# A change to a kernel

A Trainium2 kernel in raw Bass. Each change is traced through the code before it is run; then its result is given, and at the end why.

## The inputs

From the reference program:

~~~python
D_MODEL = 1024
BATCH = 1
SEQ = 512
DEPTH = 1
RET_HEADS = D_MODEL // 256
RET_QK_DIM = D_MODEL
RET_V_DIM = 2 * D_MODEL
RET_HEAD_QK = RET_QK_DIM // RET_HEADS
RET_HEAD_V = RET_V_DIM // RET_HEADS
RET_CHUNK = 128
ROPE_BASE = 10000.0
GN_EPS = 1e-5
CONV_DIM = D_MODEL
CONV_WIDTH = 31
LN_EPS = 1e-5
RMS_EPS = 1e-6
IN_SPLITS = (RET_QK_DIM, RET_QK_DIM, RET_V_DIM, RET_V_DIM, CONV_DIM, CONV_DIM, CONV_DIM, D_MODEL, D_MODEL)
IN_WIDTH = sum(IN_SPLITS)
MEM_LEN = 256
EPS = 1e-6
HEAD_DIM = 64
ATTN_WIDTH = D_MODEL // 2
ATTN_Q_HEADS = ATTN_WIDTH // HEAD_DIM
ATTN_KV_HEADS = 2
ATTN_REP = ATTN_Q_HEADS // ATTN_KV_HEADS
KV_WIDTH = ATTN_KV_HEADS * HEAD_DIM
WINDOW = 128
ATTN_BLOCK = 128
SGU_WIDTH = D_MODEL - ATTN_WIDTH
SGU_GROUP_DIM = 64
SGU_GROUPS = SGU_WIDTH // SGU_GROUP_DIM
SGU_CHUNK = 128
IN_WIDTH_2 = ATTN_WIDTH + 2 * KV_WIDTH + 2 * SGU_WIDTH
X_HEADS = 4
X_HEAD_DIM = D_MODEL // X_HEADS
N_GROUPS = 4
EXPERTS_PER_GROUP = 8
TOP_K = 2
MOE_BLOCK = 256
def setup_inputs(seed=0):
    out = dict(first_inputs(seed))
    for name, value in second_inputs(seed + 1).items():
        if name != "x":
            out[name + "_2"] = value
    return out
def setup_inputs(seed=0):
    import zlib
    import numpy as np
    out = dict(_drawn_inputs(seed))
    spreads = {}
    factors = {'conv_b': 4.25,
     'conv_ln_g': 4.19,
     'conv_ln_b': 8.0,
     'post_norm_g': 3.744,
     'q_norm_2': 2.953,
     'attn_sinks_2': 4.419,
     'sgu_norm_2': 4.14,
     'out_norm_sgu_2': 2.86,
     'norm_cross_2': 6.414,
     'norm_mem_2': 5.247,
     'cq_norm_2': 5.503,
     'ck_norm_2': 5.935,
     'norm_ffn_2': 8.0}
    for name, (base, spread) in spreads.items():
        noise = np.random.default_rng([zlib.crc32(name.encode()), seed]).standard_normal(out[name].shape)
        drawn = base * np.exp(spread * noise) if base else spread * noise
        out[name] = __import__('jax').numpy.asarray(drawn.astype(out[name].dtype))
    for name, factor in factors.items():
        out[name] = (out[name] * factor).astype(out[name].dtype)
    return out
~~~

## The kernel

This version passes the check below. Parts that the changes do not touch are left out, as marked.

~~~python
from contextlib import ExitStack
import concourse.bass as bass
import numpy as np
from concourse import mybir
P = 128
S = 512
D = 1024
MT = S // P
KT = D // P
HEADS, HQK, HV = 4, 256, 512
TAPS = 31
WIN_COLS = (1024, 1024, 2048, 2048, 1024, 1024, 1024, 1024, 1024)
# ... lines 13 to 15 left out
AH, AD = 8, 64
XH, XD = 4, 256
GROUPS, PER_GROUP = 4, 8
EXPERTS, FF = GROUPS * PER_GROUP, 512
SLOTS = 64
MAX_BLOCKS = EXPERTS + (2 * S - 1) // SLOTS + 1
RMS_EPS, GN_EPS, LN_EPS = 1e-6, 1e-5, 1e-5
NEG = -1e30
# ... lines 24 to 33 left out
def const_table():
# ... lines 35 to 38 left out
    first = np.where(np.arange(2 * P)[None, :] >= P, band, NEG)
    parts = [
# ... lines 41 to 67 left out
class Stage:
# ... lines 69 to 72 left out
    def place(self, k):
        return self.places[k]
    def before(self, k, i=0):
        b = self.places[k]
        return i * self.per[b] + (self.base[b] + self.places[:k].count(b))
def stages(n, plan):
    base, out = [0] * n, {}
    for name, uses, steps in plan:
        out[name] = st = Stage(base, uses)
        base = [b + steps * p for b, p in zip(base, st.per)]
    return out
class Chain:
    def __init__(self, eng, sem):
        self.eng, self.sem, self.base, self.count = eng, sem, 0, 0
# ... lines 87 to 89 left out
    def wait(self, but=0):
        self.eng.wait_ge(self.sem, self.base + (self.count - but))
# ... lines 92 to 103 left out
def head_banks(h):
    first, second = head_groups(h)
# ... lines 106 to 109 left out
BANK_PLAN = [
    ("hT", KT, 1), ("columns", 1, 1), ("mod", (1,), 1), ("conv", [CONV_BANKS[(k + 1) % 6] for k in range(5 * KT)], 1), ("hq0", GROUP_A, 1),
    *[stage for h in range(HEADS) for stage in head_banks(h)],
    *[(f"mix{n}", GROUP_A + GROUP_B, 1) for n in range(2)], ("mix2", GROUP_A, 1), ("gate", GROUP_B[2:], 1), ("mix2b", GROUP_B, 1),
# ... lines 114 to 119 left out
    ("h3T", [4 + t % 4 for t in range(KT)], 1), ("route", 8, 1), ("moe0", (0,), 1), ("moe_first", 4, 1),
    ("moe", 6, 1),
]
CHUNK_PLAN = [
    ("ada", 4, 1), ("conv", [(k + 1) % 3 for k in range(3 * KT)], 1), ("hq0", (1,), 1), *[(f"head{h}", (2, 0, 1), 1) for h in range(HEADS - 1)],
    (f"head{HEADS - 1}", (2, 0), 1),
# ... lines 126 to 132 stand in the diff
    first, chunk_of, ends = {}, [], {}
    def stage(name, per_chunk, last):
        first[name] = len(chunk_of)
# ... lines 136 to 138 left out
        ends.update({first[name] + p: fill for p, fill in last.items()})
# ... lines 140 to 149 left out
    used = [sum(1 for p in range(g % 4, g + 1, 4) if p not in ends) for g in range(len(chunk_of))]
    return first, chunk_of, ends, used
PIECE, PIECE_CHUNK, PIECE_FILLS, PIECE_USES = dense_pieces()
POOL_TAPS = 9
ROWS = TAPS + 3 + 5 + 3
FFN_COL = TAPS + 7
# ... lines 156 to 162 stand in the diff
            return ctx.enter_context(nc.sbuf_tensor(name, shape, dt))
        def sem(name):
            return ctx.enter_context(nc.semaphore(name))
        ring = sb("ring", [P, 3, 4096])
        const = sb("const", [P, CONSTS["freq"][1]])
        cols = sb("cols", [P, KT, ROWS])
# ... lines 169 to 177 stand in the diff
            lo, hi = CONSTS[name]
            return const[0:parts, lo:hi]
        ident = cst("ident")
        taken = [0]
        def carve(shape, at=None):
            n = int(np.prod(shape))
            lo = taken[0] if at is None else at
            assert lo + n <= ARENA, (lo, n)
            if at is None:
                taken[0] = lo + n
            v = arena[:, lo:lo + n]
            if len(shape) == 2:
                v = v.rearrange("p (a b) -> p a b", a=shape[0])
            if len(shape) == 3:
                v = v.rearrange("p (a b c) -> p a b c", a=shape[0], b=shape[1])
            return v
# ... lines 194 to 286 left out
        counts_over = carve([EXPERTS, S // SLOTS - 1])
        place_e = carve([MT, EXPERTS])
        e_tmp = carve([2 * MT, EXPERTS])
        slot_oh = carve([2 * MT, SLOTS])
# ... lines 291 to 293 left out
        h3T = carve([KT, S], at=expert_free)
        xg = carve([D])
        sg_h, t_h, hid = carve([FF]), carve([FF]), carve([FF])
# ... lines 297 to 302 stand in the diff
        assert taken[0] <= ARENA - MT * D
        top_i = sb("top_i", [P, MT, 8], U32)
        dest_i = sb("dest_i", [P, 3, 2 * MT], I32)
        slot_tok = sb("slot_tok", [SLOTS, 64], U32)
        idx = sb("idx", [SLOTS, 1], U32)
        idx_out = sb("idx_out", [SLOTS, 1], U32)
# ... lines 309 to 313 left out
        ps = ctx.enter_context(nc.psum_tensor("ps", [P, 8, 512], F32))
        bank_filled = [sem(f"bank{b}_filled") for b in range(8)]
        bank_drained = [sem(f"bank{b}_drained") for b in range(8)]
        weights_landed = [sem(f"weights{s}_landed") for s in range(3)]
        weights_used = [sem(f"weights{s}_used") for s in range(3)]
# ... lines 319 to 321 left out
        act_own, dve_own, dve_moe = (sem(n) for n in ("act_own", "dve_own", "dve_moe"))
# ... lines 323 to 354 left out
        y_low_ready, y_sum_ready = sem("y_low_ready"), sem("y_sum_ready")
        idx_ready, xg_in, xgT_hi, sg_h_ready, hid_ready, hidT_hi, y_added, y_blk_free = (sem(n) for n in (
# ... lines 357 to 365 stand in the diff
        block_w_ready, slot_w_ready, idx_out_ready = sem("block_w_ready"), sem("slot_w_ready"), sem("idx_out_ready")
        settled = sem("settled")
# ... lines 368 to 395 left out
        def piece_released(eng, g):
            if g in PIECE_FILLS:
                stage, k = PIECE_FILLS[g]
                eng.wait_ge(bank_filled[banks[stage].place(k)], banks[stage].before(k) + 1)
            else:
                eng.wait_ge(piece_used[g % 4], PIECE_USES[g])
        block = ctx.enter_context(nc.Block())
        @block.sync
        def _(sp):
            def chunk(stage, j, halves, i=0):
                st = chunks[stage]
                s, n = st.place(j), st.before(j, i)
                if not (isinstance(n, int) and n == 0):
                    sp.wait_ge(weights_used[s], n)
                for dst, src in halves(ring[:, s, :]):
                    sp.dma_start(dst, src).then_inc(weights_landed[s], 16)
# ... lines 412 to 419 left out
            sp.dma_start(c_col, a["c"][0].rearrange("(p t) -> p t", t=KT)).then_inc(c_in, 16)
# ... lines 421 to 441 left out
            for h in range(HEADS):
                chunk(f"head{h}", 0, lambda r: pair(r, w_in[:, :, OFF_V + h * HV:OFF_V + (h + 1) * HV]))
                chunk(f"head{h}", 1, lambda r: pair(r, w_in[:, :, OFF_Z + h * HV:OFF_Z + (h + 1) * HV]))
                if h:
                    sp.wait_ge(decay_used, h * MT)
                sp.dma_start(decay, a["decay"][h]).then_inc(decay_in, 16)
# ... lines 448 to 450 left out
            def mix_chunk(j):
                src = (w_ret[:, 0:KT], w_ret[:, KT:], w_conv)[j // 2]
                stage, use = ("mix", j) if j < 3 else ("mix_rest", j - 3)
                chunk(stage, use, lambda r: pair(r, src[:, :, j % 2 * 512:(j % 2 + 1) * 512]))
            def mix_gates(j):
                if j:
                    sp.wait_ge(gates_used, j)
                sp.dma_start(gates, gates_dram[j % 2 * 4:j % 2 * 4 + 4, :, j // 2, :].rearrange("t p n -> p t n")).then_inc(gates_in, 16)
            for j in range(3):
                mix_chunk(j)
            sp.wait_ge(gates_stored, (KT + 1) * 16)
            sp.wait_ge(retT_ready, HEADS * 4)
# ... lines 463 to 466 left out
            sp.wait_ge(actT_ready, 3 * KT)
            sp.dma_start(post_g, a["post_norm_g"].partition_broadcast(P)).then_inc(rows_in, 16)
            sp.dma_start(bada[0:1, :], a["b_ada"][:, 2 * D:]).then_inc(rows_in, 16)
# ... lines 470 to 481 left out
            sp.wait_ge(actT_ready, 5 * KT)
            for dst, v in ((qn_row, "q_norm_2"), (kn_row, "k_norm_2"), (sgun_row, "sgu_norm_2"), (sink_row, "attn_sinks_2")):
                sp.dma_start(dst, row(a[v]).partition_broadcast(P)).then_inc(gains_in, 16)
            sp.wait_ge(weights_used[2], chunks["moe"].before(2))
            sp.dma_start(sgu_w, a["sgu_w_2"].rearrange("g i j -> i g j")).then_inc(sguw_in, 16)
            project("out2", tiles(a["w_out_2"]))
            sp.wait_ge(actT_ready, 6 * KT)
            sp.dma_start(mem, a["mem_2"][0].rearrange("(m p) d -> p m d", p=P)).then_inc(mem_in, 16)
            for dst, v in ((cqn_row, "cq_norm_2"), (ckn_row, "ck_norm_2")):
                sp.dma_start(dst, row(a[v]).partition_broadcast(P)).then_inc(mem_in, 16)
            sp.dma_start(ffn_row, row(a["norm_ffn_2"]).partition_broadcast(P)).then_inc(ffn_in, 16)
            sp.dma_start(wr[:, :, 0:GROUPS], tiles(a["w_router_group_2"])).then_inc(ffn_in, 16)
            for g in range(GROUPS):
                lo = 8 + g * PER_GROUP
                sp.dma_start(wr[:, :, lo:lo + PER_GROUP], tiles(a["w_router_expert_2"][g])).then_inc(ffn_in, 16)
# ... lines 497 to 528 stand in the diff
        @block.tensor
        def _(pe):
            def landed(stage, j, i=0):
                st = chunks[stage]
                pe.wait_ge(weights_landed[st.place(j)], (st.before(j, i) + 1) * 32)
                return ring[:, st.place(j), :]
            def bank(stage, k, i=0):
                st = banks[stage]
                n = st.before(k, i)
                if not (isinstance(n, int) and n == 0):
                    pe.wait_ge(bank_drained[st.place(k)], n)
                return ps[:, st.place(k), :]
            def filled(stage, k, last):
                last.then_inc(bank_filled[banks[stage].place(k)], 1)
            def product(o, lhs, rhs):
                for k, (l, r) in enumerate(zip(lhs, rhs)):
                    mm = pe.matmul(o, l, r, start=(k == 0), stop=(k == len(lhs) - 1))
                return mm
            def turn(stage, k, pieces, n=P, i=0):
                o = bank(stage, k, i)
                pe.nop().then_inc(settled, 1)
                for q, piece in enumerate(pieces):
                    rows = piece.shape[0]
                    f = int(np.prod(piece.shape[1:]))
                    mm = pe.transpose(o[0:f, q * n:q * n + rows], piece, ident[0:rows, 0:rows])
                filled(stage, k, mm)
            def project(stage, srcT, mtiles, widths, rows_wait=None):
                k = 0
                for j, n in enumerate(widths):
                    r = landed(stage, j)
                    w = r[:, 0:KT * n].rearrange("p (k n) -> p k n", k=KT)
                    for m in range(mtiles):
                        o = bank(stage, k)
                        mm = product(o[:, 0:n], [srcT[:, t, m * P:(m + 1) * P] for t in range(KT)],
                                     [w[:, t, :] for t in range(KT)])
                        mm.then_inc(bank_filled[banks[stage].place(k)], 1)
                        k += 1
            def split_product(o, lhs, rhs, start, stop):
                pe.matmul(o, lhs[1], rhs[0], start=start, stop=False)
                pe.matmul(o, lhs[0], rhs[1], start=False, stop=False)
                return pe.matmul(o, lhs[0], rhs[0], start=False, stop=stop)
            def hi_lo(v):
                return [v[:, h] for h in range(2)]
# ... lines 572 to 577 left out
            def split_project(stage, widths, g, first_bank=0, ready=None):
                k = first_bank
                for n in widths:
                    ks = 1024 // n
                    for q in range(KT // ks):
                        w = split(g).rearrange("p h (k n) -> p h k n", k=ks)
                        for m in range(MT):
                            o = bank(stage, k + m) if q == 0 else ps[:, banks[stage].place(k + m), :]
                            for c in range(ks):
# ... lines 587 to 589 left out
                                mm = split_product(o[:, 0:n], hi_lo(actT[:, :, t, m * P:(m + 1) * P]),
# ... lines 591 to 607 left out
            for g in range(4):
                pe.wait_ge(ada_ready, g + 1)
                for c in range(4):
                    mm = product(o[:, 4 * g + c:4 * g + c + 1], [ada_sum[:, 2 * g + q, c * P:(c + 1) * P] for q in range(2)],
# ... lines 612 to 617 left out
            first = [(bank("conv", n), conv_weights(n)) for n in range(2)]
            for t in range(KT):
                pe.wait_ge(actT_ready, t + 1)
                for n, (o, w) in enumerate(first):
                    mm = conv_step(o, w, t)
# ... lines 623 to 718 left out
            for gp in range(4):
                o = bank("sgu", gp).rearrange("p (a c d) -> p a c d", a=2, c=MT)
                for c in range(2):
                    g = 2 * gp + c
                    mm = pe.matmul(o[:, c], sgu_wT[:, g, :], g_tok[:, :, g * AD:(g + 1) * AD], start=True, stop=True)
                filled("sgu", gp, mm)
            for n in range(MT):
# ... lines 726 to 732 left out
                for hd in range(AH):
# ... lines 734 to 736 left out
                    for w in halves:
                        mm = pe.matmul(o[:, hd * AD:(hd + 1) * AD], pT[:, 2 * hd + w, :],
# ... lines 739 to 761 left out
            for m in range(MT):
                for hp in range(2):
                    o = bank("xs", 2 * m + hp).rearrange("p (a k) -> p a k", a=2)
                    for c in range(2):
                        hd = 2 * hp + c
                        mm = product(o[:, c, :], [xqT[:, 2 * hd + q, m * P:(m + 1) * P] for q in range(2)],
# ... lines 768 to 779 left out
            def logits(t):
                pe.wait_ge(h3T_ready if t % 2 else h3T_even, t // 2 + 1)
                for m in range(MT):
                    o = ps[:, banks["route"].place(m), :] if t else bank("route", m)
                    mm = pe.matmul(o[:, 0:LOGITS], h3T[:, t, m * P:(m + 1) * P], wr[:, t, :], start=(t == 0), stop=(t == KT - 1))
# ... lines 785 to 796 left out
            mm = product(o[:, MT * EXPERTS:(MT + 1) * EXPERTS], [cst("ones")], [oh_before[:, MT, :]])
            filled("route", 4, mm)
            o = bank("route", 6)[0:SLOTS, 0:64]
            for q in range(2 * MT):
                if q % MT == 0:
                    pe.wait_ge(slot_oh_ready, q // MT + 1)
                mm = pe.matmul(o, slot_oh[:, q, :], block_oh[:, q, :], start=q == 0, stop=q == 2 * MT - 1)
            filled("route", 6, mm)
            pe.wait_ge(plan_col_ready, 1)
            filled("route", 5, pe.transpose(bank("route", 5)[0:1, 0:P], plan_col, ident))
            def turn_slots(stage, k, rows, n, i=0):
                o = bank(stage, k, i)
                pe.nop().then_inc(settled, 1)
                for q in range(n):
                    mm = pe.transpose(o[:, q * SLOTS:(q + 1) * SLOTS], rows[0:SLOTS, :].rearrange("s (p t) -> s t p", t=n)[:, q, :],
                                      ident[0:SLOTS, 0:SLOTS])
                filled(stage, k, mm)
            pe.wait_ge(plan_ready, 2)
            steps = pe.snap(pe.value_load(n_steps[0:1, 0:1], min_val=EXPERTS - 1, max_val=MAX_BLOCKS - 1))
            pe.wait_ge(xg_in, 16)
            turn_slots("moe0", 0, xg, KT)
# ... lines 818 to 835 stand in the diff
                st = banks["moe"]
                ys = [bank("moe", 4 + g, c) for g in range(2)]
# ... lines 838 to 854 stand in the diff
                                       [block_w[:, q, :] for q in range(2 * MT)]))
            turn_hidden("moe_first", 0)
            with pe.Fori(0, steps) as r:
                up("moe", r + 1, r)
                down(r)
                turn_hidden("moe", r + 1, r)
            down(steps)
        @block.scalar
        def _(act):
            own = Chain(act, act_own)
            def full(stage, k, i=0):
                st = banks[stage]
                act.wait_ge(bank_filled[st.place(k)], st.before(k, i) + 1)
                return ps[:, st.place(k), :]
            def drained(stage, k, ins):
                ins.then_inc(bank_drained[banks[stage].place(k)], 1)
            def release(stage, j):
                act.nop().then_inc(weights_used[chunks[stage].place(j)], 1)
            split_to = [0]
            def ahead(upto):
                for g in range(split_to[0], upto):
                    stage, j, k, _ = PIECE_CHUNK[g]
                    st = chunks[stage]
                    if k == 0:
                        act.wait_ge(weights_landed[st.place(j)], (st.before(j) + 1) * 32)
                    if g >= 4:
                        piece_released(act, g - 4)
                    act.copy(parts[:, g % 4, 0, :], ring[:, st.place(j), k * 1024:(k + 1) * 1024]).then_inc(dense_hi, 1)
                split_to[0] = max(upto, split_to[0])
            sets = [0]
            def roots(src, dst, eps_col, scale=1.0):
                sets[0] += 1
                act.wait_ge(ms_ready, sets[0])
                act.activation(dst, src, ACT.Sqrt, bias=eps[:, eps_col:eps_col + 1], scale=scale).then_inc(rms_ready, 1)
# ... lines 889 to 892 left out
            for v in per_feature:
                act.dma_start(colrows[at:at + v.shape[0], :], v).then_inc(cols_in, 16)
# ... lines 895 to 1062 left out
            for k in range(16):
# ... lines 1064 to 1066 left out
                dst, n = ((q_tok, 512), (kv_tok, 256), (u_tok, 512), (g_tok, 512))[j]
# ... lines 1068 to 1076 left out
            for n in range(MT):
                act.wait_ge(smax_ready, n + 1)
                half = 16 * (n % 2)
# ... lines 1080 to 1130 left out
            for k in range(8):
                take("xpT", k, xpT[:, k, :], done=xpT_ready)
# ... lines 1133 to 1139 left out
            for t in range(1, KT, 2):
                own(act.activation(h3T[:, t, :], full("h3T", t), ACT.Copy, scale=cols[:, t, FFN_COL:FFN_COL + 1]))
                own.wait()
# ... lines 1143 to 1158 stand in the diff
            act.wait_ge(gate_in, 2)
            act.activation(dl, dl, ACT.Exp).then_inc(gate_ready, 1)
            act.wait_ge(plan_ready, 2)
            steps = act.snap(act.value_load(n_steps[0:1, 0:1], min_val=EXPERTS - 1, max_val=MAX_BLOCKS - 1))
            def high_hidden(stage, i=0):
# ... lines 1164 to 1204 stand in the diff
            own = Chain(dve, dve_own)
            def full(stage, k, i=0):
                st = banks[stage]
                dve.wait_ge(bank_filled[st.place(k)], st.before(k, i) + 1)
                return ps[:, st.place(k), :]
            def drained(stage, k, ins):
                ins.then_inc(bank_drained[banks[stage].place(k)], 1)
            def mean_squares(srcs, dst, junk, ready_n=None):
                for m, s in enumerate(srcs):
                    own(dve.tensor_tensor_reduce(out=junk, in0=s, in1=s, scale=1.0, scalar=0.0, op0=ALU.mult,
                                                 op1=ALU.add, accum_out=dst[:, m:m + 1]))
# ... lines 1216 to 1273 left out
            def weigh_rows(stage, j, dst):
                st = chunks[stage]
# ... lines 1276 to 1488 left out
                        own(dve.tensor_tensor(gate_post[:, g * 512:(g + 1) * 512], full("gate", g),
                                              post_g[:, g * 512:(g + 1) * 512], ALU.mult))
# ... lines 1491 to 1713 left out
                own(dve.scalar_tensor_tensor(out=lg[:, m, :], in0=full("route", m)[:, 0:LOGITS], scalar=st_r[:, m:m + 1],
                                             in1=no_group, op0=ALU.mult, op1=ALU.add))
# ... lines 1716 to 1782 left out
            drained("route", 4, dve.nop())
# ... lines 1784 to 1812 left out
            own(dve.tensor_scalar(slot_tok[:, :], full("route", 6)[0:SLOTS, 0:64], float(SKIPPED),
                                  cst("last_row")[0:SLOTS, :], ALU.add, ALU.min))
            own.wait()
            drained("route", 6, dve.nop())
            dve.nop().then_inc(slots_ready, 1)
            own(dve.tensor_copy(plan_row[:, :], full("route", 5)[0:1, 0:P]))
            own.wait()
            drained("route", 5, dve.nop())
# ... lines 1821 to 1830 stand in the diff
            own.wait()
            own(dve.tensor_tensor(tden, tden, gsum, ALU.mult))
# ... lines 1833 to 1838 left out
            own.wait()
            dve.nop().then_inc(block_w_ready, 1)
# ... lines 1841 to 1849 stand in the diff
                drained(stage, 3, dve.tensor_tensor(hidT[:, :, 1, :], o, hidT[:, :, 0, :].bitcast(F32), ALU.subtract))
            def add_rows(c):
                dve.wait_ge(y_blk_free, c + 1)
                dve.wait_ge(y_low_ready, (c + 1) * 2)
                for g in range(2):
                    moe(dve.tensor_tensor(y_blk[0:SLOTS, g * 512:(g + 1) * 512], full("moe", 4 + g, c)[0:SLOTS, :],
                                          y_low[0:SLOTS, g * 512:(g + 1) * 512], ALU.add))
                moe.wait()
                for g in range(2):
                    drained("moe", 4 + g, dve.nop())
# ... lines 1860 to 1906 stand in the diff
            moe.count = 0
# ... lines 1908 to 1914 stand in the diff
            own = Chain(pool, pool_own)
            split_to = [0]
            def lows(upto):
                for g in range(split_to[0], upto):
                    stage, j, k, last = PIECE_CHUNK[g]
                    st = chunks[stage]
                    pool.wait_ge(dense_hi, g + 1)
                    pool.tensor_tensor(parts[:, g % 4, 1, :], ring[:, st.place(j), k * 1024:(k + 1) * 1024],
                                       parts[:, g % 4, 0, :].bitcast(F32), ALU.subtract).then_inc(dense_split, 1)
                    if last:
                        pool.wait_ge(dense_split, g + 1)
                        pool.nop().then_inc(weights_used[st.place(j)], 1)
# ... lines 1927 to 1939 left out
            for i in range(KT):
                lows(5 * i + 7)
                taps(i, 2, 5)
                lows(5 * i + 8)
# ... lines 1944 to 1954 stand in the diff
            pool.wait_ge(slots_ready, 1)
            def gather(b):
                pool.tensor_copy(idx[:, :], slot_tok[:, bass.ds(b, 1)]).then_inc(idx_ready, 1)
                pool.wait_ge(idx_ready, b + 1)
                pool.nop().then_inc(settled, 1)
                pool.indirect_dma_start(xg[0:SLOTS, :], None, h3_rows, bass.IndirectOffsetOnAxis(ap=idx[:, 0:1], axis=0),
                                        bounds_check=S - 1, oob_is_err=False).then_inc(xg_in, 16)
            def add_to_out(c):
                pool.wait_ge(y_sum_ready, c + 1)
                pool.tensor_copy(idx_out[:, :], slot_tok[:, bass.ds(c, 1)]).then_inc(idx_out_ready, 1)
                pool.wait_ge(idx_out_ready, c + 1)
                pool.nop().then_inc(settled, 1)
                pool.indirect_dma_start(out[0], bass.IndirectOffsetOnAxis(ap=idx_out[:, 0:1], axis=0), y_blk[0:SLOTS, :], None,
                                        bounds_check=S - 1, oob_is_err=False, compute_op=ALU.add).then_inc(y_added, 16)
# ... lines 1969 to 1971 left out
            def turned(stage, i=0):
                st = banks[stage]
                pool.wait_ge(bank_filled[st.place(0)], st.before(0, i))
# ... lines 1975 to 1994 stand in the diff
            add_to_out(steps)
_INS = ["x", "c", "positions", "w_ada", "b_ada", "pre_norm_g", "w_in", "conv_w", "conv_b", "conv_ln_g", "conv_ln_b",
# ... lines 1997 to 2012 left out
~~~

## The check

Each version is built for the chip and then run in the instruction-level simulator with its race detector on. The run must end, and the outputs must be finite and agree with the reference within bounds. A version can fail by a data race, a semaphore race, a deadlock, NaN or inf, wrong values, a read of memory that it has not written, or a refusal by the build. The simulator fills memory that was never written with NaN and refuses most reads of bytes that still belong to an earlier tile.

## Change 1, to the kernel above

~~~diff
--- before.py
+++ after.py
@@ -126,7 +126,6 @@
     ("mix", (1, 2, 0), 1), ("gate", (1, 2), 1), ("mix_rest", (0, 1, 2), 1), ("out", 2, 1), ("in2", (2, 0, 1, 0), 1),
     ("out2", 2, 1), ("xk", 2, 1), ("xv", 2, 1), ("xq", 2, 1), ("xout", 2, 1), ("moe", 3, 1),
 ]
-MOE_PIECES = [("moe_first", 8, 1), ("moe", 12, 1)]
 def mix_use(n, k):
     return ("mix2b", k - 4) if n == 2 and k >= 4 else (f"mix{n}", k)
 def dense_pieces():
@@ -156,7 +155,7 @@
 LOGITS = 8 + EXPERTS
 BLOCK2_COLS = 5
 def build(nc, a, out):
-    banks, chunks, pieces = stages(8, BANK_PLAN), stages(3, CHUNK_PLAN), stages(4, MOE_PIECES)
+    banks, chunks = stages(8, BANK_PLAN), stages(3, CHUNK_PLAN)
     ctx = ExitStack()
     with ctx:
         def sb(name, shape, dt=F32):
@@ -169,9 +168,13 @@
         sgub = sb("sgub", [P, 8])
         act_parts = sb("act_parts", [P, 2 * KT * S], F32R)
         actT = act_parts[:, :].rearrange("p (h t n) -> p h t n", h=2, t=KT)
-        xgT = act_parts[:, 0:2 * KT * SLOTS].rearrange("p (h t n) -> p h t n", h=2, t=KT)
+        xgT = act_parts[:, 0:2 * KT * SLOTS].rearrange("p (t h n) -> p t h n", h=2, t=KT)
         hidT = act_parts[:, 2 * KT * SLOTS:2 * (KT + 4) * SLOTS].rearrange("p (t h n) -> p t h n", h=2, t=4)
         parts = sb("parts", [P, 4, 2, 1024], F32R)
+        more_parts = act_parts[:, 2048:8192].rearrange("p (s h n) -> p s h n", s=3, h=2)
+        def piece_parts(n):
+            s = (n - 4) % 7
+            return parts[:, s] if s < 4 else more_parts[:, s - 4]
         small = sb("small", [P, 512])
         arena = sb("arena", [P, ARENA])
         def cst(name, parts=P):
@@ -297,6 +300,8 @@
         y_blk = carve([D])
         taken[0] = expert_free + KT * S
         y_low = carve([D])
+        xg_whole = carve([KT, 2, SLOTS])
+        twice = carve([SLOTS])
         block_w = block_oh
         slot_w = carve([64])
         assert taken[0] <= MT * D + 10 * D + 2 * XD + D
@@ -357,9 +362,10 @@
             "idx_ready", "xg_in", "xgT_hi_ready", "sg_h_ready", "hid_ready", "hidT_hi_ready", "y_added", "y_blk_free"))
         half_landed = [sem(f"expert_half{n}_landed") for n in range(6)]
         piece_hi = sem("piece_hi_ready")
-        piece_split = [sem(f"piece{n}_split") for n in range(12)]
+        piece_split = {n: sem(f"piece{n}_split") for n in range(4, 12)}
+        w1_half_used = sem("w1_half_used")
         piece_used = [sem(f"parts{n}_used") for n in range(4)]
-        moe_used = [sem(f"moe_parts{n}_used") for n in range(3)]
+        up_used, down_used = sem("up_pieces_used"), sem("down_pieces_used")
         dense_split = sem("dense_pieces_split")
         pool_own, actT_hi, h3T_ready = sem("pool_own"), sem("actT_hi_ready"), sem("h3T_ready")
         conv_stored, conv_back = sem("conv_stored"), sem("conv_back")
@@ -497,32 +503,50 @@
             for stage, w in (("xk", "w_ck_2"), ("xv", "w_cv_2"), ("xq", "w_cq_2"), ("xout", "w_co_2")):
                 project(stage, tiles(a[w]))
             experts_w = [a[n].rearrange("e (p t) f -> e p (t f)", p=P) for n in ("w1_2", "w3_2", "w2_2")]
-            def expert_weights(j, expert, before=None):
+            def expert_half(j, n, expert):
                 src = experts_w[j][bass.ds(expert, 1)].rearrange("o p n -> p (o n)")
+                sp.dma_start(ring[:, j, n * 2048:(n + 1) * 2048],
+                             src[:, n * 2048:(n + 1) * 2048]).then_inc(half_landed[2 * j + n], 16)
+            def split_half(j, n, expert, blocks):
+                for c in range(2):
+                    sp.wait_ge(piece_split[4 * j + 2 * n + c], blocks)
+                sp.nop().then_inc(settled, 1)
+                expert_half(j, n, expert)
+            def w1_first(expert, blocks):
+                sp.wait_ge(w1_half_used, blocks)
+                sp.nop().then_inc(settled, 1)
+                expert_half(0, 0, expert)
+            def w1_second(expert, stage, i=0):
+                st = banks[stage]
+                sp.wait_ge(bank_filled[st.place(1)], st.before(1, i) + 1)
+                sp.nop().then_inc(settled, 1)
+                expert_half(0, 1, expert)
+            for j in (1, 0, 2):
+                sp.wait_ge(weights_used[j], chunks["moe"].before(j))
                 for n in range(2):
-                    dst, half = ring[:, j, n * 2048:(n + 1) * 2048], src[:, n * 2048:(n + 1) * 2048]
-                    for c in range(2):
-                        if before is not None:
-                            sp.wait_ge(piece_split[4 * j + 2 * n + c], before)
-                    sp.dma_start(dst, half).then_inc(half_landed[2 * j + n], 16)
-            for j in (2, 0, 1):
-                sp.wait_ge(weights_used[j], chunks["moe"].before(j))
-                expert_weights(j, 0)
+                    expert_half(j, n, 0)
             sp.wait_ge(row_ready, 3 * MT)
             sp.dma_start(h3_rows.rearrange("(m p) d -> p m d", p=P), h3_tok).then_inc(h3_stored, 16)
             sp.dma_start(out_v, x).then_inc(out_done, 16)
-            for j in range(2):
-                expert_weights(j, 1, 1)
+            w1_first(1, 1)
+            for n in range(2):
+                split_half(1, n, 1, 1)
+            w1_second(1, "moe_first")
             sp.wait_ge(plan_ready, 2)
             steps = sp.snap(sp.value_load(n_steps[0:1, 0:1], min_val=EXPERTS - 1, max_val=MAX_BLOCKS - 1))
             def planned(b):
                 return sp.snap(sp.value_load(plan_row[0:1, bass.ds(b, 1)], min_val=0, max_val=EXPERTS - 1))
             with sp.Fori(0, sp.snap(steps - 1)) as r:
                 e, e_before = planned(r + 2), planned(r + 1)
-                for j in range(2):
-                    expert_weights(j, e, r + 2)
-                expert_weights(2, e_before, r + 1)
-            expert_weights(2, planned(steps), steps)
+                w1_first(e, r + 2)
+                for n in range(2):
+                    split_half(1, n, e, r + 2)
+                w1_second(e, "moe", r)
+                for n in range(2):
+                    split_half(2, n, e_before, r + 1)
+            e = planned(steps)
+            for n in range(2):
+                split_half(2, n, e, steps)
             sp.wait_ge(out_done, 16)
             sp.wait_ge(y_added, steps * 16 + 16)
             sp.nop().then_inc(settled, 1)
@@ -818,18 +842,28 @@
             def up(stage, b, i=0):
                 st = banks[stage]
                 pe.wait_ge(bank_drained[st.place(0)], st.before(0, i))
-                for j in range(2):
-                    o = bank(stage, 1 + j, i)[0:SLOTS, :]
-                    for n in range(4):
-                        pe.wait_ge(piece_split[4 * j + n], b + 1)
-                        for c in range(2):
-                            t = 2 * n + c
-                            mm = split_product(o, hi_lo(xgT[:, :, t, :]), hi_lo(parts[:, n, :, c * 512:(c + 1) * 512]),
-                                               t == 0, t == KT - 1)
-                        if n == 3:
-                            filled(stage, 1 + j, mm)
-                        else:
-                            mm.then_inc(moe_used[n], 1)
+                o = bank(stage, 1, i)
+                for t in range(KT):
+                    if t % 4 == 0:
+                        pe.wait_ge(half_landed[t // 4], (b + 1) * 16)
+                    mm = pe.matmul(o, xg_whole[:, t].rearrange("p h s -> p (h s)"), ring[:, 0, t * 512:(t + 1) * 512],
+                                   start=t == 0, stop=t == KT - 1)
+                    if t == 3:
+                        mm.then_inc(w1_half_used, 1)
+                filled(stage, 1, mm)
+                o = bank(stage, 2, i)
+                for n in range(4, 8):
+                    pe.wait_ge(piece_split[n], b + 1)
+                    w = piece_parts(n)
+                    for c in range(2):
+                        t = 2 * (n - 4) + c
+                        rows = xgT[:, t].rearrange("p h s -> p (h s)")
+                        pe.matmul(o, rows, w[:, 0, c * 512:(c + 1) * 512], start=t == 0, stop=False)
+                        mm = pe.matmul(o, rows, w[:, 1, c * 512:(c + 1) * 512], start=False, stop=t == KT - 1)
+                    if n == 7:
+                        filled(stage, 2, mm)
+                    else:
+                        mm.then_inc(up_used, 1)
                 pe.wait_ge(xg_in, (b + 2) * 16)
                 turn_slots(stage, 0, xg, KT, i)
             def down(c):
@@ -838,17 +872,23 @@
                 pe.wait_ge(bank_drained[st.place(3)], st.before(3, c))
                 for n in range(4):
                     pe.wait_ge(piece_split[8 + n], c + 1)
+                    w = piece_parts(8 + n)
                     for g in range(2):
                         rows = hidT[:, n].rearrange("p h s -> p (h s)")
-                        pe.matmul(ys[g], rows, parts[:, n, 0, g * 512:(g + 1) * 512], start=n == 0, stop=False)
-                        mm = pe.matmul(ys[g], rows, parts[:, n, 1, g * 512:(g + 1) * 512], start=False, stop=n == 3)
+                        pe.matmul(ys[g], rows, w[:, 0, g * 512:(g + 1) * 512], start=n == 0, stop=False)
+                        mm = pe.matmul(ys[g], rows, w[:, 1, g * 512:(g + 1) * 512], start=False, stop=n == 3)
                         if n == 3:
                             filled("moe", 4 + g, mm)
                     if n < 3:
-                        mm.then_inc(moe_used[n], 1)
+                        mm.then_inc(down_used, 1)
             def turn_hidden(stage, b, i=0):
                 pe.wait_ge(hid_ready, b + 1)
-                turn_slots(stage, 3, hid, 4, i)
+                o = bank(stage, 3, i)
+                pe.nop().then_inc(settled, 1)
+                for q in range(4):
+                    mm = pe.matmul(o[:, q * SLOTS:(q + 1) * SLOTS], hid.rearrange("s (p t) -> s t p", t=4)[:, q, :],
+                                   twice, start=True, stop=True)
+                filled(stage, 3, mm)
             up("moe_first", 0)
             pe.wait_ge(block_w_ready, 1)
             filled("route", 7, product(bank("route", 7)[0:SLOTS, 0:64], [slot_oh[:, q, :] for q in range(2 * MT)],
@@ -1143,16 +1183,15 @@
                 drained("h3T", t, act.nop())
                 act.nop().then_inc(h3T_ready, 1)
             def high(n, block, used=None, ends=None):
-                j = n // 4
-                act.wait_ge(half_landed[2 * j + n % 4 // 2], (block + 1) * 16)
+                act.wait_ge(half_landed[2 * (n // 4) + n % 4 // 2], (block + 1) * 16)
                 if ends is not None:
                     full(*ends)
                 elif used is not None:
-                    act.wait_ge(moe_used[n % 4], used)
-                act.copy(parts[:, n % 4, 0, :], ring[:, j, n % 4 * 1024:(n % 4 + 1) * 1024]).then_inc(piece_hi, 1)
+                    act.wait_ge(down_used if n in (8, 9, 10) else up_used, used)
+                act.copy(piece_parts(n)[:, 0, :], ring[:, n // 4, n % 4 * 1024:(n % 4 + 1) * 1024]).then_inc(piece_hi, 1)
             for g in range(len(PIECE_CHUNK) - 4, len(PIECE_CHUNK)):
                 piece_released(act, g)
-            for n in range(4):
+            for n in range(4, 8):
                 high(n, 0)
             act.wait_ge(gate_in, 1)
             act.activation(gexp, gexp, ACT.Exp).then_inc(gate_ready, 1)
@@ -1164,41 +1203,44 @@
                 o = full(stage, 3, i)
                 act.copy(hidT[:, :, 0, :], o[:, 0:4 * SLOTS].rearrange("p (t n) -> p t n", t=4)).then_inc(hidT_hi, 1)
             def high_rows(stage, k, i=0):
-                act.copy(xgT[:, 0].rearrange("p t n -> p (t n)"), full(stage, k, i)).then_inc(xgT_hi, 1)
-            def up(stage, b, first, i=0, ends=None):
-                for n in range(first, first + 3):
-                    high(n, b, used=pieces[stage].before(n, i))
-                high(first + 3, b, ends=ends)
-                if first == 4:
-                    act.activation(sg_h[0:SLOTS, :], full(stage, 1, i)[0:SLOTS, :], ACT.Sigmoid).then_inc(sg_h_ready, 1)
+                o = full(stage, k, i).rearrange("p (t n) -> p t n", t=KT)
+                act.copy(xg_whole, o.unsqueeze(2).to_broadcast([P, KT, 2, SLOTS])).then_inc(xgT_hi, 1)
+                act.copy(xgT[:, :, 0, :], o).then_inc(xgT_hi, 1)
+            def gate(stage, i=0):
+                act.activation(sg_h, full(stage, 1, i), ACT.Sigmoid).then_inc(sg_h_ready, 1)
             def low_rows(c):
                 for g in range(2):
                     act.copy(y_low[0:SLOTS, g * 512:(g + 1) * 512],
                              full("moe", 4 + g, c)[SLOTS:2 * SLOTS, :]).then_inc(y_low_ready, 1)
-            def down(c):
-                for n in range(3):
-                    high(8 + n, c, used=pieces["moe"].before(8 + n, c))
-                high(11, c, ends=("moe", 2, c))
             high_rows("moe0", 0)
-            up("moe_first", 0, 4, ends=("moe_first", 1))
+            gate("moe_first")
             high_rows("moe_first", 0)
-            up("moe", 1, 0, ends=("moe_first", 2))
+            act.copy(slot_w[SLOTS:2 * SLOTS, :], full("route", 7)[0:SLOTS, 0:64]).then_inc(slot_w_ready, 1)
+            for n in (4, 5, 6):
+                high(n, 1, used=n - 3)
+            high(7, 1, ends=("moe_first", 2))
             high_hidden("moe_first")
-            up("moe", 1, 4, ends=("moe", 1))
-            down(0)
+            for n in (8, 9, 10):
+                high(n, 0)
+            gate("moe")
+            high(11, 0, used=4)
             high_rows("moe", 0)
             with act.Fori(0, act.snap(steps - 1)) as r:
-                up("moe", r + 2, 0, r + 1, ends=("moe", 5, r))
+                high(4, r + 2, ends=("moe", 5, r))
+                for n in (5, 6):
+                    high(n, r + 2, used=r * 3 + n)
+                high(7, r + 2, ends=("moe", 2, r))
                 low_rows(r)
                 high_hidden("moe", r)
-                up("moe", r + 2, 4, r + 1, ends=("moe", 1, r + 1))
-                down(r + 1)
+                for n in (8, 9, 10):
+                    high(n, r + 1, used=r * 3 + (n - 7))
+                gate("moe", r + 1)
+                high(11, r + 1, used=r * 3 + 7)
                 high_rows("moe", 0, r + 1)
             low_rows(act.snap(steps - 1))
             high_hidden("moe", act.snap(steps - 1))
-            for n in range(3):
-                high(8 + n, steps, used=pieces["moe"].before(n, steps))
-            high(11, steps, ends=("moe", 5, act.snap(steps - 1)))
+            for n in range(8, 12):
+                high(n, steps, ends=("moe", 5, act.snap(steps - 1)))
             low_rows(steps)
         @block.vector
         def _(dve):
@@ -1821,10 +1863,8 @@
             dve.nop().then_inc(plan_ready, 1)
             def low(n, done):
                 dve.wait_ge(piece_hi, done + 1)
-                dve.tensor_tensor(parts[:, n % 4, 1, :], ring[:, n // 4, n % 4 * 1024:(n % 4 + 1) * 1024],
-                                  parts[:, n % 4, 0, :].bitcast(F32), ALU.subtract).then_inc(piece_split[n], 1)
-            for n in range(3):
-                low(n, n)
+                dve.tensor_tensor(piece_parts(n)[:, 1, :], ring[:, n // 4, n % 4 * 1024:(n % 4 + 1) * 1024],
+                                  piece_parts(n)[:, 0, :].bitcast(F32), ALU.subtract).then_inc(piece_split[n], 1)
             dve.wait_ge(gate_ready, 2)
             own(dve.tensor_reduce(gsum, gexp.rearrange("p (m g) -> p m g", g=GROUPS), AX.X, ALU.add))
             own(dve.tensor_scalar(tden, dl, 1.0, None, ALU.add))
@@ -1841,9 +1881,8 @@
             steps = dve.snap(dve.value_load(n_steps[0:1, 0:1], min_val=EXPERTS - 1, max_val=MAX_BLOCKS - 1))
             moe = Chain(dve, dve_moe)
             def rest(stage, k, dst, i=0):
-                n = dst.shape[2] * dst.shape[3]
-                d = [dst[:, h].rearrange("p t n -> p (t n)") for h in range(2)]
-                drained(stage, k, dve.tensor_tensor(d[1], full(stage, k, i)[:, 0:n], d[0].bitcast(F32), ALU.subtract))
+                o = full(stage, k, i).rearrange("p (t n) -> p t n", t=KT)
+                drained(stage, k, dve.tensor_tensor(dst[:, :, 1, :], o, dst[:, :, 0, :].bitcast(F32), ALU.subtract))
             def low_hidden(stage, c, i=0):
                 dve.wait_ge(hidT_hi, c + 1)
                 o = full(stage, 3, i)[:, 0:4 * SLOTS].rearrange("p (t n) -> p t n", t=4)
@@ -1860,47 +1899,47 @@
                 dve.nop().then_inc(y_sum_ready, 1)
             def gate(stage, b, i=0):
                 dve.wait_ge(sg_h_ready, b + 1)
-                moe(dve.tensor_tensor(t_h[0:SLOTS, :], full(stage, 1, i)[0:SLOTS, :], sg_h[0:SLOTS, :], ALU.mult))
+                moe(dve.tensor_tensor(t_h, full(stage, 1, i), sg_h, ALU.mult))
                 moe.wait()
                 drained(stage, 1, dve.nop())
             def hidden(stage, b, i=0):
-                w = slot_w[0:SLOTS, b:b + 1] if isinstance(b, int) else slot_w[0:SLOTS, bass.ds(b, 1)]
-                moe(dve.scalar_tensor_tensor(out=hid[0:SLOTS, :], in0=full(stage, 2, i)[0:SLOTS, :], scalar=w,
-                                             in1=t_h[0:SLOTS, :], op0=ALU.mult, op1=ALU.mult))
+                w = slot_w[:, b:b + 1] if isinstance(b, int) else slot_w[:, bass.ds(b, 1)]
+                moe(dve.scalar_tensor_tensor(out=hid, in0=full(stage, 2, i), scalar=w, in1=t_h, op0=ALU.mult, op1=ALU.mult))
                 moe.wait()
                 drained(stage, 2, dve.nop())
                 dve.nop().then_inc(hid_ready, 1)
-                dve.wait_ge(xgT_hi, b + 2)
+                dve.wait_ge(xgT_hi, b * 2 + 4)
                 rest(stage, 0, xgT, i)
-            dve.wait_ge(xgT_hi, 1)
+            dve.wait_ge(xgT_hi, 2)
             rest("moe0", 0, xgT)
-            for n in (4, 5, 6):
-                low(n, n)
+            for n in (4, 5, 6, 7):
+                low(n, n - 4)
+            own(dve.tensor_tensor(twice, ident[:, 0:SLOTS], ident[:, SLOTS:2 * SLOTS], ALU.add))
             gate("moe_first", 0)
             own(dve.tensor_copy(slot_w[0:SLOTS, :], full("route", 7)[0:SLOTS, 0:64]))
             own.wait()
+            dve.wait_ge(slot_w_ready, 1)
             drained("route", 7, dve.nop())
             hidden("moe_first", 0)
-            for n in (0, 1, 2):
-                low(n, 8 + n)
+            for n in (4, 5, 6, 7):
+                low(n, n)
             low_hidden("moe_first", 0)
-            for n in (4, 5, 6):
-                low(n, 8 + n)
+            for n in (8, 9, 10):
+                low(n, n)
             gate("moe", 1)
-            for n in (8, 9, 10):
-                low(n, 8 + n)
+            low(11, 11)
             hidden("moe", 1)
             with dve.Fori(0, dve.snap(steps - 1)) as r:
                 moe.enter(r, 4)
-                for n in (0, 1, 2):
-                    low(n, r * 12 + (20 + n))
+                for n in (4, 5, 6, 7):
+                    low(n, r * 8 + (8 + n))
                 low_hidden("moe", r + 1, r)
+                low(8, r * 8 + 16)
                 add_rows(r)
-                for n in (4, 5, 6):
-                    low(n, r * 12 + (20 + n))
+                for n in (9, 10):
+                    low(n, r * 8 + (8 + n))
                 gate("moe", r + 2, r + 1)
-                for n in (8, 9, 10):
-                    low(n, r * 12 + (20 + n))
+                low(11, r * 8 + 19)
                 hidden("moe", r + 2, r + 1)
             assert moe.at == moe.per, (moe.at, moe.per)
             moe.base = steps * moe.per
@@ -1908,7 +1947,7 @@
             low_hidden("moe", steps, dve.snap(steps - 1))
             add_rows(dve.snap(steps - 1))
             for n in (8, 9, 10, 11):
-                low(n, steps * 12 + n)
+                low(n, steps * 8 + (n - 4))
             add_rows(steps)
         @block.gpsimd
         def _(pool):
@@ -1944,11 +1983,6 @@
                 taps(i, 5, POOL_TAPS)
                 lows(5 * i + 9)
             lows(len(PIECE_CHUNK))
-            def low(n, done):
-                pool.wait_ge(piece_hi, done + 1)
-                pool.tensor_tensor(parts[:, n % 4, 1, :], ring[:, n // 4, n % 4 * 1024:(n % 4 + 1) * 1024],
-                                   parts[:, n % 4, 0, :].bitcast(F32), ALU.subtract).then_inc(piece_split[n], 1)
-            low(3, 3)
             pool.wait_ge(h3_stored, 16)
             pool.wait_ge(plan_ready, 1)
             steps = pool.snap(pool.value_load(n_steps[0:1, 0:1], min_val=EXPERTS - 1, max_val=MAX_BLOCKS - 1))
@@ -1975,20 +2009,14 @@
             gather(0)
             turned("moe_first")
             gather(1)
-            low(7, 7)
             turned("moe", 0)
             gather(2)
-            for n in (3, 7, 11):
-                low(n, 8 + n)
             pool.wait_ge(out_done, 16)
             pool.nop().then_inc(y_blk_free, 1)
             with pool.Fori(0, pool.snap(steps - 1)) as r:
+                add_to_out(r)
                 turned("moe", r + 1)
                 gather(r + 3)
-                low(3, r * 12 + 23)
-                add_to_out(r)
-                for n in (7, 11):
-                    low(n, r * 12 + (20 + n))
                 added(r)
             add_to_out(pool.snap(steps - 1))
             added(pool.snap(steps - 1))
~~~

### Trace

1. The diff, in order.
- `MOE_PIECES` and `pieces` go.
- `xgT` becomes (t h n). `more_parts` takes act_parts columns 2048:8192, and `piece_parts(n)` picks one of seven slots.
- The arena gains `xg_whole` (1024 columns) and `twice` (64).
- Semaphores: `piece_split` keeps 4..11; `w1_half_used`, `up_used` and `down_used` arrive; `moe_used` goes.
- SP: w1, w3 and w2 halves get separate release waits.
- PE: w1 is multiplied straight from the ring in fp32. w3 uses 128 stacked rows, and `turn_hidden` multiplies by `twice`.
- ACT: new copy order, two copies in `high_rows`, 128-row sigmoid, and a copy of route bank 7 into slot_w[64:128].
- DVE: takes every `low`; gate and hidden work on 128 rows.
- Pool: loses `low`; `add_to_out(r)` moves ahead of `gather(r + 3)`.

2. Layout. act_parts has 2·8·512 = 8192 columns: xgT 0:1024, hidT 1024:1536, more_parts 2048:8192 (3·2·1024). They are disjoint. Pieces 4..7 map to parts 0..3, 8..10 to more_parts 0..2, and 11 to (11-4)%7 = 0. Only pieces 4 and 11 share a slot. Before piece 8 first lands, old actT is long dead: routing and the first `up` follow its projections in PE order.

3. Is slot 0 reused too early? `up_used` rises three times per block, so piece 4 of block b gives 3b+1. `high(11, 0, used=4)` waits for block 1; in the loop `r*3 + 7` equals 3(r+2)+1, block r+2. In return, `high(4, r + 2, ends=("moe", 5, r))` waits for down(r), which finished piece 11 of r. PE matmuls complete in program order, as the Trainium skill's TensorE page states, so a later fill covers earlier reads.

4. Other slots. `high(n, 1, used=n - 3)` gives 1, 2, 3 for block 0. Loop pieces 5 and 6 wait 3r+5 and 3r+6, exactly block r+1's counts; piece 7 waits bank 2 of that block. Pieces 8..10 wait `r*3 + (n-7)`, down(r)'s 3r+1..3r+3. After the loop all four wait bank 5 of down(steps-1), which follows up(steps). These waits protect every slot.

5. Does `piece_hi` match DVE's order? ACT copies 4..7 (counts 1..4), 4..7 (5..8), 8..10 (9..11), 11 (12). DVE waits `n - 4 + 1`, then n+1: the same. At r=0 ACT makes 13..20 in order 4..7, 8, 9, 10, 11; DVE asks 13..16, 17, 18, 19, 20. Stride is 8. The tail starts at 12+8(steps-1) = 8·steps+4, and `low(8, steps * 8 + 4)` waits one more. Equal.

6. Ring reuse. w1 half 0 is freed by t==3's `w1_half_used`, half 1 by bank 1's fill. Iteration r asks r+2, meaning block r+1, and fetches r+2. w3 waits pieces 4..7 split r+2 times, w2 pieces 8..11 split r+1 times. `low` follows the ACT copy, so both ring readers are done. Each half has its own semaphore with one DMA in flight.

7. xg buffers. PE `up` waits bank 0 drained; `rest` drains after both `xgT_hi` increments: 2 first, then `b * 2 + 4` = 4, 6, and 2r+8 against ACT's 2r+8. Overwriting waits for the turn's fill, which follows that block's matmuls on PE. Reads and writes are enclosed.

8. Values. xg_whole repeats each token column, so bank 1's two row halves both hold the full gate product. Bank 2's halves hold high and low rows against both weight parts. hid multiplies each by the same t_h and weight, and `twice` (ones at k=s and k=s+64) sums them. Thus 4·64 columns of hidden result come out transposed. Rows 64..127 of sg_h, t_h and hid are written before reading. `own.wait()` after the slot_w copy also covers `twice`, before `hid_ready`.

9. Operand legality. The DVE sum of identities starts both inputs at partition 0. gate and hidden take one PSUM tensor each. ACT's copy to partitions 64:128 shifts by 64, as low_rows does the other way. fp32 operands meet fp32 in the w1 product; xgT and parts are both F32R.

10. Can Pool's move close a cycle? `add_to_out(r)` needs add_rows(r), hence down(r) and low_rows(r). DVE reaches add_rows(r) after low 4..7 of r+2, low_hidden(r+1) and low(8); those need down(r), turn_hidden(r+1) and w2 for r+1. None needs gather(r+3). PE wants it only in up(r+2), after down(r) and turn_hidden(r+1). `added(r)` is left out; no new dependency is visible there. ACT's high_hidden in the prelude needs hid from DVE, which needs `slot_w_ready`, already issued earlier on ACT. No cycle.

11. Chain counts: add_rows 2, gate 1, hidden 1 equal `enter(r, 4)`. hid is rewritten only after low_hidden waited on bank 3, so PE has read it.

12. Route bank 7. ACT runs `act.copy(slot_w[SLOTS:2 * SLOTS, :], full("route", 7)...)`; DVE runs `tensor_copy(slot_w[0:SLOTS, :], full("route", 7)...)`. Both wait only on the fill. Are these reads ordered? No: `slot_w_ready` is awaited after DVE's copy. The destinations are disjoint, and the drain comes after both. The Trainium skill's PSUM page says two engines reading one bank and quadrant at once collide on silicon, reads included, with wrong data. So the hazard is real on the chip if they overlap. No byte is written by either read, and overlap is schedule-dependent: ACT first makes two 512-element copies after the turn, while DVE waits only on gate and the fill.

13. Arena: xg_whole and twice add 1088 columns before the slot_w carve. The base lines are left out, so the asserted total cannot be formed.

14. Weighing: counters, slots, ring halves and arithmetic all close. The riskiest new access is the pair of route-7 reads. The line `dve.wait_ge(slot_w_ready, 1)` closes the slot_w data and the drain, but not simultaneous reading; a bank conflict there is the leading failure, possible but not certain. The forecast leans to a pass.

Verdict before the run: it passes the check (chance of passing: 62 in 100).

### Result

The version failed with a data race.

~~~text
PsumBankConflict: PSUM bank conflict (core 0): Activation READ(ps) and the earlier DVE READ(ps) both use PSUM bank 7, partitions 0-31, and nothing orders them: the earlier instruction is DVE instruction #990 and engine Activation is only synchronized with DVE instructions through #987.
Prior Instruction I-10297 : DVE TensorCopy wait:S[bank7_filled]>=38 out=[dt.float32@arena_set+13416:[[21740, 64], [1, 64]]] in=[dt.float32@ps_set+3584:[[4096, 64], [1, 64]]]  update:S[dve_own]++1
Current Instruction I-7572 : ACT TensorCopy wait:S[bank7_filled]>=38 out=[dt.float32@arena_set+1404776:[[21740, 64], [1, 64]]] in=[dt.float32@ps_set+3584:[[4096, 64], [1, 64]]]  update:S[slot_w_ready]++1
~~~

## Trying a fix

Step 12 found it: the unordered pair on bank 7, partitions 0-31, is DVE TensorCopy I-10297 (#990) and ACT TensorCopy I-7572. Both wait only for `bank7_filled`; ACT knows DVE through #987. Moving DVE's existing `slot_w_ready` wait ahead of its copy supplies the order without another semaphore.

~~~diff
--- before.py
+++ after.py
@@ -1917,7 +1917,7 @@
             own(dve.tensor_tensor(twice, ident[:, 0:SLOTS], ident[:, SLOTS:2 * SLOTS], ALU.add))
             gate("moe_first", 0)
+            dve.wait_ge(slot_w_ready, 1)
             own(dve.tensor_copy(slot_w[0:SLOTS, :], full("route", 7)[0:SLOTS, 0:64]))
             own.wait()
-            dve.wait_ge(slot_w_ready, 1)
             drained("route", 7, dve.nop())
             hidden("moe_first", 0)
~~~

DVE now reads bank 7 only after ACT's read has completed, and the drain still follows both. No count or space changes. ACT reaches its copy through `gate("moe_first")` and `high_rows("moe_first", 0)`, which need PE, Pool and DVE work before the moved wait, so no cycle appears. `own.wait()` still covers `twice`. The remaining risk is a later fault in the loop or in left-out lines, hidden because the first run stopped here. Chance of passing: 83 in 100.

The patched version passed the check.

The run confirms that ordering the two reads suffices and that the moved wait closes no cycle in this check; the patched version was not run on a chip. The patch cures the fault. It gives up the overlap of the two copies. By the printed code the opposite order would do too, but ACT's copy would then need a wait on DVE's copy.

## Why change 1 failed

The rule that decides is the check's and the Trainium skill's PSUM page's: accesses of two engines to one bank and 32-partition quadrant must be ordered, two reads included. Before change 1 the printed lines give DVE alone a read of route bank 7, so its wait on PE's fill was enough. That page says overlapping reads mostly return wrong data, which here would be the weights in `slot_w` that `hidden` multiplies by.

The trace in hindsight. Step 12 reached the cause: it asked of the two reads "Are these reads ordered?" and answered "No". Step 14 went wrong: it called the conflict "possible but not certain" and leaned "to a pass". It weighed the pair by whether the copies would meet in time, and step 12 offered in mitigation that "No byte is written by either read". The check asks for an ordering, and the page cited in step 12 counts reads against reads. The position of `dve.wait_ge(slot_w_ready, 1)`, after DVE's copy, together with an ACT copy that does not wait for DVE's, was enough to forecast the failure; the patched version only moves that line.

Step 12 also miscounts: `high_rows` does not make "two 512-element copies". With `to_broadcast([P, KT, 2, SLOTS])` the first writes 8·2·64 = 1024 elements per partition, and the second 512.

To carry over. When a change lets another engine access a 32-partition quadrant of a PSUM bank, even only to read it, find a wait, or a chain of waits, that orders that access against every other engine's access there; a shared wait on the fill and disjoint destinations do not order two reads, and a drain that follows both does not either.
